# A change to a kernel

A Trainium2 kernel in Tile. Each change is traced through the code before it is run; then its result is given, and at the end why.

## The inputs

From the reference program:

~~~python
D_MODEL = 1024
BATCH = 1
SEQ = 2048
DEPTH = 1
CHUNK = 64
Q_BLOCK = 128
SB_HEAD_DIM = 64
SB_HEADS = (D_MODEL // 2) // SB_HEAD_DIM
SB_WIDTH = SB_HEADS * SB_HEAD_DIM
GLA_HEADS = 4
GLA_DV = (D_MODEL // 2) // GLA_HEADS
GLA_DK = GLA_DV // 2
GLA_VWIDTH = GLA_HEADS * GLA_DV
GLA_KWIDTH = GLA_HEADS * GLA_DK
GLA_GATE_RANK = 16
GLA_TAU = 16.0
MIX_WIDTH = SB_WIDTH + GLA_VWIDTH
D_FF = 2816
CONV_WIDTH = 3
N_MOD = 6
EPS = 1e-6
IN_SPLITS = (SB_WIDTH, SB_WIDTH, SB_WIDTH,
             GLA_KWIDTH, GLA_KWIDTH, GLA_VWIDTH,
             GLA_VWIDTH, GLA_GATE_RANK)
IN_WIDTH = sum(IN_SPLITS)
kernel_name = "hybrid_stickbreak_gla_convffn_adaln"
_drawn_inputs = setup_inputs
def setup_inputs(seed: int = 0) -> dict:
    key = jax.random.key(seed)
    ks = jax.random.split(key, 18)
    def nrm(k, shape, scale):
        return jax.random.normal(k, shape, jnp.float32) * scale
    L, D = DEPTH, D_MODEL
    return {
        "x": nrm(ks[0], (BATCH, SEQ, D), 1.0),
        "c": nrm(ks[1], (BATCH, D), 1.0),
        "w_ada": nrm(ks[2], (L, D, N_MOD * D), 0.5 * D ** -0.5),
        "b_ada": nrm(ks[3], (L, N_MOD * D), 0.01),
        "g_norm1": 1.0 + nrm(ks[4], (L, D), 0.02),
        "w_in": nrm(ks[5], (L, D, IN_WIDTH), D ** -0.5),
        "w_fg2": nrm(ks[6], (L, GLA_GATE_RANK, GLA_KWIDTH), GLA_GATE_RANK ** -0.5),
        "b_fg2": nrm(ks[7], (L, GLA_KWIDTH), 0.1),
        "g_gla_out": 1.0 + nrm(ks[8], (L, GLA_VWIDTH), 0.02),
        "w_out": nrm(ks[9], (L, MIX_WIDTH, D), MIX_WIDTH ** -0.5),
        "g_norm2": 1.0 + nrm(ks[10], (L, D), 0.02),
        "w_up": nrm(ks[11], (L, D, 2 * D_FF), D ** -0.5),
        "w_conv": nrm(ks[12], (L, CONV_WIDTH, 2 * D_FF), CONV_WIDTH ** -0.5),
        "b_conv": nrm(ks[13], (L, 2 * D_FF), 0.01),
        "w_down": nrm(ks[14], (L, D_FF, D), D_FF ** -0.5),
        "g_final": 1.0 + nrm(ks[15], (D,), 0.02),
    }
def setup_inputs(seed=0):
    import zlib
    import numpy as np
    out = dict(_drawn_inputs(seed))
    spreads = {}
    factors = {'b_ada': 2.767,
     'g_norm1': 2.809,
     'g_gla_out': 6.869,
     'g_norm2': 4.149,
     'b_conv': 22.0,
     'g_final': 8.244}
    for name, (base, spread) in spreads.items():
        noise = np.random.default_rng([zlib.crc32(name.encode()), seed]).standard_normal(out[name].shape)
        drawn = base * np.exp(spread * noise) if base else spread * noise
        out[name] = __import__('jax').numpy.asarray(drawn.astype(out[name].dtype))
    for name, factor in factors.items():
        out[name] = (out[name] * factor).astype(out[name].dtype)
    return out
~~~

## The kernel

This version passes the check below. Parts that the changes do not touch are left out, as marked.

~~~python
from contextlib import ExitStack
import concourse.bass as bass
import concourse.tile as tile
from concourse import mybir
from concourse._compat import with_exitstack
from concourse.masks import make_identity
F = mybir.dt.float32
R = mybir.dt.float32r
B16 = mybir.dt.bfloat16
AF = mybir.ActivationFunctionType
ALU = mybir.AluOpType
PSUM = bass.MemoryType.PSUM
DRAM = bass.MemoryType.DRAM
P = 128
T = 2048
D = 1024
KD = D // P
CH = 512
NCH = T // CH
H = 8
HD = 64
GH = 4
DFF = 2816
NF = DFF // P
EPS = 1e-6
BIG = -1.0e30
LEAD = 8
LATE = 2
ZA = 1
NZ = 2
NB = 3
WI = 5
ST = 24
FR = 1.5
FA = 6
NV = 5
NQ = 2
ADA = ((2,2,2,2,1,1,1,1,1,0,1),(1,1,1,1,1,1,0,0,0,0,0))
PREP = ((0,0,0,0,1,0,1,0,1,0,1),(1,0,1,0,1,1,0,0,0,0,0))
NAH = 3
NA = 2
C_Q, C_K, C_V, C_GQ, C_GK, C_GV, C_GG, C_GF = 0, 512, 1024, 1536, 1792, 2048, 2560, 3072
@with_exitstack
def hybrid_block(ctx, tc, x, c, w_ada, b_ada, g1, w_in, w_fg2, b_fg2, g_gla, w_out, g2,
                 w_up, w_conv, b_conv, w_down, g_fin, out):
    nc = tc.nc
    act, dve, pool, pe, dma = nc.scalar, nc.vector, nc.gpsimd, nc.tensor, nc.sync
    sto = nc.sync
    xf = x[0]
    of = out[0]
    w_ada, w_in, w_out, w_up, w_down = w_ada[0], w_in[0], w_out[0], w_up[0], w_down[0]
    w_adak = w_ada.rearrange("(k p) n -> p k n", p=P)
    w_ink = w_in.rearrange("(k p) n -> p k n", p=P)
    w_upk = w_up.rearrange("(k p) n -> p k n", p=P)
    def sb(stack, name, bufs, side=None):
        return stack.enter_context(tc.tile_pool(name=name, bufs=bufs, side=side, reuse_waits="tile"))
    def psp(stack, name, bufs, side=None):
        return stack.enter_context(tc.tile_pool(name=name, bufs=bufs, space=PSUM, side=side, reuse_waits="tile"))
    def f32(ap):
        return ap.bitcast(F)
    def transpose(o, i):
        pe.transpose(out=o, in_=i, identity=ident)
    const = ctx.enter_context(tc.tile_pool(name="const", bufs=1))
    dram = ctx.enter_context(tc.tile_pool(name="scratch", bufs=1, space=DRAM))
    def scratch(name, shape):
        return [dram.tile(shape, F, name=f"{name}{j}") for j in range(NCH)]
# ... lines 67 to 71 left out
    wo_s = [dram.tile([P, 2, D], F, name=f"wo_s{k}") for k in range(KD)]
    mg_hi, mg_lo = scratch("mg_hi", [512, CH]), scratch("mg_lo", [512, CH])
    x2_s = scratch("x2_s", [CH, D])
    mods = {n: dram.tile([P, D], F, name=f"mod_{n}") for n in ("a2", "s2", "gt1", "gt2")}
    h2_s = scratch("h2_s", [D, CH])
    t_s = [dram.tile([4, CH, CH], F, name=f"t_s{i}") for i in range(2)]
    hid_s = [dram.tile([DFF, 2, CH], F, name=f"hid_s{i}") for i in range(2)]
    ident = const.tile([P, P], F, name="ident")
    make_identity(nc, ident)
    ones = const.tile([P, P], F, name="ones")
    pool.memset(ones, 1.0)
    neghalf = const.tile([P, 4], F, name="neghalf")
    pool.memset(neghalf, -0.5)
    cols_a = const.tile([P, 36], F, name="cols_a")
    conv_w = const.tile([P, 3, 2 * NF], F, name="conv_w")
    conv_b = const.tile([P, 2 * NF], F, name="conv_b")
    sc = const.tile([P, KD], F, name="sc")
    def rstd_of(small, ss, n):
        w = ss.shape[-1]
        ms = small.tile([P, w], F, name="ms", tag=f"ms{w}")
        dve.tensor_scalar(out=ms, in0=ss, scalar1=1.0 / n, scalar2=EPS, op0=ALU.mult, op1=ALU.add)
        rs = small.tile([P, w], F, name="rs", tag=f"rs{w}")
        pool.tensor_tensor(out=rs, in0=ms, in1=neghalf[:, :w], op=ALU.pow)
        return rs
    def norm_mod(small, xt, ht, a_bc, s_bc, eng):
        ss = small.tile([P, 1], F, name="ss")
        act.activation(out=ht, in_=xt, func=AF.Square, accum_out=ss)
        rs = rstd_of(small, ss, D)
        dve.scalar_tensor_tensor(out=ht, in0=xt, scalar=rs[:, 0:1], in1=a_bc, op0=ALU.mult, op1=ALU.mult)
        eng.tensor_tensor(out=ht, in0=ht, in1=s_bc, op=ALU.add)
    def split_from_psum(hi, lo, ps):
        act.activation(out=hi, in_=ps, func=AF.Copy)
        dve.tensor_tensor(out=lo, in0=ps, in1=f32(hi), op=ALU.subtract)
# ... lines 105 to 109 left out
    hp0 = sb(hst, "hp0", 1)
    ps_mm = psp(bst, "ps_mm", 2, "right")
    ast = sb(binner, "ast", 2)
    small = sb(binner, "smallb", 2)
# ... lines 114 to 118 left out
    r0 = gone.tile([60, P], F, name="r0", tag="rows")
    dma.dma_start(out=r0[0:8], in_=c.rearrange("o (k p) -> (o k) p", p=P))
    cols_b = cols_a[:, 20:36].rearrange("p (i k) -> p i k", i=2)
    def silu_c():
        tp = ps_tp.tile([P, CH], F, name="tp")
        pe.transpose(out=tp[:, :8], in_=r0[0:8], identity=ident[:8, :8])
        dve.tensor_copy(out=cols_a[:, 0:8], in_=tp[:, :8])
        a = act.activation(out=sc, in_=cols_a[:, 0:8], func=AF.Sigmoid)
        return a, dve.tensor_tensor(out=sc, in0=sc, in1=cols_a[:, 0:8], op=ALU.mult)
    def other_cols():
        dma.dma_start(out=r0[32:36], in_=g_gla.rearrange("o (k p) -> (o k) p", p=P))
        dma.dma_start(out=r0[36:44], in_=g1.rearrange("o (k p) -> (o k) p", p=P))
        dma.dma_start(out=r0[44:60], in_=b_ada[:, 0:2 * D].rearrange("o (k p) -> (o k) p", p=P))
        tp = ps_tp.tile([P, CH], F, name="tp")
        pe.transpose(out=tp[:, :28], in_=r0[32:60], identity=ident[32:60, 32:60])
        dve.tensor_copy(out=cols_a[:, 8:36], in_=tp[:, :28])
    def ada_sum(m, acc):
        for k in range(KD):
            w = ast.tile([P, D], F, name="ast")
            dma.dma_start(out=w, in_=w_adak[:, k, m * D:(m + 1) * D])
            if k == 0:
                dve.tensor_scalar(out=acc, in0=w, scalar1=sc[:, 0:1], scalar2=None, op0=ALU.mult)
            else:
                dve.scalar_tensor_tensor(out=acc, in0=w, scalar=sc[:, k:k + 1], in1=acc, op0=ALU.mult, op1=ALU.add)
            if k % 2:
                yield
    def ada(m, plus, dst, g_row=None):
        bb = gone.tile([P, D], F, name="rowb")
# ... lines 147 to 149 left out
        for n in range(2):
            sl = slice(n * CH, (n + 1) * CH)
            ps = ps_mm.tile([P, CH], F, name="mm")
            pe.matmul(out=ps, lhsT=ones, rhs=acc[:, sl], start=True, stop=True)
            dve.scalar_tensor_tensor(out=dst[:, sl], in0=ps, scalar=plus, in1=bb[:, sl], op0=ALU.add, op1=ALU.add)
        if g_row is not None:
            gb = gone.tile([P, D], F, name="rowb")
            dma.dma_start(out=gb, in_=g_row.broadcast_to([P, D]))
            dve.tensor_tensor(out=dst, in0=dst, in1=gb, op=ALU.mult)
    ab1 = gone.tile([P, 2, KD], F, name="ab1")
    accs1 = []
    def ada_sums(part, between=()):
        for _ in ada_steps(part, between):
            pass
    def ada_steps(part, between=()):
        acc = gone.tile([P, 2, CH], F, name="la" if part else "mod")
        accs1.append(acc)
        af = acc.rearrange("p m n -> p (m n)")
        for k in range(KD):
# ... lines 169 to 173 left out
            else:
                dve.scalar_tensor_tensor(out=af, in0=w, scalar=sc[:, k:k + 1], in1=af, op0=ALU.mult, op1=ALU.add)
            if k % 2 and between:
                between[k // 2]()
            yield
    def ada_cols(part):
        acc = accs1[part]
        tp1 = ps_tp.tile([P, CH], F, name="tp")
        ks = slice(part * 4, part * 4 + 4)
        for m in range(2):
            for k in range(4):
                pe.matmul(out=tp1[:, m * 4 + k:m * 4 + k + 1], lhsT=acc[:, m, k * P:(k + 1) * P], rhs=ones[:, 0:1],
                          start=True, stop=True)
        tv = tp1[:, :8].rearrange("p (m k) -> p m k", m=2)
        dve.tensor_tensor(out=ab1[:, :, ks], in0=tv, in1=cols_b[:, :, ks], op=ALU.add)
        dve.scalar_tensor_tensor(out=ab1[:, 1, ks], in0=ab1[:, 1, ks], scalar=1.0,
                                 in1=cols_a[:, 12 + part * 4:16 + part * 4], op0=ALU.add, op1=ALU.mult)
    def ada_rest():
        for m, plus, name, g_row in ((2, 1.0, "gt1", None), (4, 1.0, "a2", g2[0:1, :]), (3, 0.0, "s2", None),
                                     (5, 1.0, "gt2", None)):
            t_ = gone.tile([P, D], F, name="mod")
            yield from ada(m, plus, t_, g_row)
            sto.dma_start(out=mods[name], in_=t_)
    def conv_cols():
        for j in range(4):
            yield
            rows = gone.tile([2 * NF, P], F, name="rows")
            src = b_conv[0] if j == 3 else w_conv[0, j]
            dma.dma_start(out=rows, in_=src.rearrange("(k p) -> k p", p=P))
            tpc = ps_tp.tile([P, CH], F, name="tp")
            pe.transpose(out=tpc[:, :2 * NF], in_=rows, identity=ident[:2 * NF, :2 * NF])
            dve.tensor_copy(out=conv_b if j == 3 else conv_w[:, j], in_=tpc[:, :2 * NF])
    suf = gone.tile([P, P], F, name="suf")
    pool.memset(suf, 1.0)
# ... lines 208 to 210 left out
    ind = gone.tile([P, 2], F, name="ind")
# ... lines 212 to 215 left out
    for i in range(2):
        s = gone.tile([P, 2, 256], F, name=f"state{i}")
        pool.memset(s, 0.0)
        states.append(s)
    def split(dst, src, lo_eng):
        n = src.shape[-1]
        act.activation(out=dst[:, 0:n], in_=src, func=AF.Copy)
        lo_eng.tensor_tensor(out=dst[:, n:2 * n], in0=src, in1=f32(dst[:, 0:n]), op=ALU.subtract)
    turn = [0]
    def w_block(c0):
        s = wst.tile([P, KD * P], F, name="wst")
        dma.dma_start(out=s.rearrange("p (k n) -> p k n", k=KD), in_=w_ink[:, :, c0:c0 + P])
        w = wr.tile([P, 2 * KD * P], R, name="wr")
        turn[0] += 1
        split(w, s, pool if turn[0] % 2 else dve)
        return [(w[:, k * P:(k + 1) * P], w[:, D + k * P:D + (k + 1) * P]) for k in range(KD)]
    def w_rows(c0, n, pl=None):
        step = D // n
        res = []
        for k0 in range(0, KD, step):
            s = pl.tile([P, D], F, name="ast") if pl else wst.tile([P, D], F, name="wst")
            dma.dma_start(out=s.rearrange("p (k n) -> p k n", k=step), in_=w_ink[:, k0:k0 + step, c0:c0 + n])
            w = wr.tile([P, 2 * D], R, name="wr")
            turn[0] += 1
            split(w, s, pool if turn[0] % 2 else dve)
            for i in range(step):
                res.append((w[:, i * n:(i + 1) * n], w[:, D + i * n:D + (i + 1) * n]))
        return res
    hs = {}
    xs = {}
    def norm_x(j, tt):
        xt = xp.tile([P, D], F, name="xt")
        dma.dma_start(out=xt, in_=xf[j * CH + tt * P:j * CH + (tt + 1) * P, :])
        junk = gone.tile([P, D], F, name="junk")
        ss = small.tile([P, 1], F, name="ss")
        act.activation(out=junk, in_=xt, func=AF.Square, accum_out=ss)
        rs = rstd_of(small, ss, D)
        dve.tensor_scalar(out=xt, in0=xt, scalar1=rs[:, 0:1], scalar2=None, op0=ALU.mult)
        xs[j, tt] = xt
    def turn_x(j, k):
        if k == 0:
            hp = hp1 if j % 2 else hp0
            hs[j] = (hp.tile([P, KD, CH], R, name="hh"), hp.tile([P, KD, CH], R, name="hl"))
        hh, hl = hs[j]
        tp = ps_tp.tile([P, CH], F, name="tp")
        for tt in range(4):
            transpose(tp[:, tt * P:(tt + 1) * P], xs[j, tt][:, k * P:(k + 1) * P])
        h = ev.tile([P, CH], F, name="eq")
# ... lines 264 to 268 left out
        act.activation(out=hh[:, k], in_=h, func=AF.Copy)
        (pool if k % 2 and j else dve).tensor_tensor(out=hl[:, k], in0=h, in1=f32(hh[:, k]), op=ALU.subtract)
    def col_mm(w, hs, ks=range(KD), ps=None):
        if ps is None:
            ps = ps_mm.tile([P, CH], F, name="mm")
        hh, hl = hs
        for k in ks:
            wh, wl = w[k]
            pe.matmul(out=ps, lhsT=wh, rhs=hh[:, k], start=k == 0, stop=False)
            pe.matmul(out=ps, lhsT=wh, rhs=hl[:, k], start=False, stop=False)
            pe.matmul(out=ps, lhsT=wl, rhs=hh[:, k], start=False, stop=k == KD - 1)
        return ps
    def row_mm(w, n, hs, tt, ks=range(KD), ps=None):
        if ps is None:
            ps = ps_mm.tile([P, CH], F, name="mm")
        hh, hl = hs
        sl = slice(tt * P, (tt + 1) * P)
        for k in ks:
            wh, wl = w[k]
            pe.matmul(out=ps[:, :n], lhsT=hh[:, k, sl], rhs=wh, start=k == 0, stop=False)
            pe.matmul(out=ps[:, :n], lhsT=hh[:, k, sl], rhs=wl, start=False, stop=False)
            pe.matmul(out=ps[:, :n], lhsT=hl[:, k, sl], rhs=wh, start=False, stop=k == KD - 1)
        return ps
    def gla_load(ti):
        j, tt = ti // 4, ti % 4
        tsl = slice(tt * P, (tt + 1) * P)
        gs = gl.tile([P, 1536], F, name="gs")
        dma.dma_start(out=gs, in_=g_s[j][tsl, :])
        qT = gl.tile([P, 2, P], F, name="qT")
        dma.dma_start(out=qT, in_=g_q[j].rearrange("(a p) t -> p a t", p=P)[:, :, tsl])
        return gs, qT
    def gla_tile(ti):
        j, tt = ti // 4, ti % 4
# ... lines 302 to 305 left out
        dp = ps_g.tile([P, CH], F, name="g")
# ... lines 307 to 309 left out
        ed = gl.tile([P, 260], F, name="ed")
        act.activation(out=ed, in_=dp[:, :260], func=AF.Exp, scale=1.0 / 16.0)
        kds = []
        for cc in range(2):
            kd = gl.tile([P, 256], F, name="kd")
            dve.scalar_tensor_tensor(out=kd, in0=ed[:, :256], scalar=ind[:, cc:cc + 1], in1=gs[:, 0:256],
                                     op0=ALU.mult, op1=ALU.mult)
            kds.append(kd)
        yield
        for cc in range(2):
            kv = ps_g.tile([P, CH], F, name="g")
# ... lines 321 to 333 left out
        op = ps_g.tile([P, CH], F, name="go", bufs=1)
# ... lines 335 to 338 left out
        sq = gl.tile([P, CH], F, name="sq", bufs=1)
        act.activation(out=sq, in_=op, func=AF.Square)
        ss = small.tile([P, 4], F, name="ss4")
# ... lines 342 to 348 left out
        tp = ps_tp.tile([P, CH], F, name="tp")
        for h in range(4):
            transpose(tp[:, h * P:(h + 1) * P], sq[:, h * P:(h + 1) * P])
        mh = gl.tile([P, CH], R, name="mh", bufs=1)
        ml = gl.tile([P, CH], R, name="ml", bufs=1)
        split_from_psum(mh, ml, tp)
        for t_, s_ in ((mh, mg_hi), (ml, mg_lo)):
            sto.dma_start(out=s_[j].rearrange("(h p) t -> p h t", p=P)[:, :, tsl],
                          in_=f32(t_.rearrange("p (h t) -> p h t", h=4)))
    def ev_tile(name, dt, n=CH):
        return ev.tile([P, n], dt, name=name)
    def prepare_w_out(k):
        s = wst.tile([P, D], F, name="wst")
        dma.dma_start(out=s, in_=w_out[k * P:(k + 1) * P, :])
        if not gate:
            gt = gone.tile([P, D], F, name="la")
            dma.dma_start(out=gt, in_=mods["gt1"])
            gate.append(gt)
        if k < 4:
            dve.tensor_tensor(out=s, in0=s, in1=gate[0], op=ALU.mult)
# ... lines 369 to 371 left out
        w = wr.tile([P, 2 * D], R, name="wr")
# ... lines 373 to 376 left out
    def gla_inputs(j, wq, wk, begun=None):
# ... lines 378 to 391 left out
        ps = ps_mm.tile([P, CH], F, name="mm")
        for k in range(KD):
            for i in range(2):
                pe.matmul(out=ps[:32], lhsT=wf[:, k], rhs=hs[j][i][:, k], start=k == 0 and i == 0,
                          stop=k == KD - 1 and i == 1)
        gf = gl.tile([33, CH], F, name="gf", bufs=1)
        pool.memset(gf[32:33], 1.0)
# ... lines 399 to 401 left out
        e1 = gone.tile([P, D], F, name="junk")
        la = gone.tile([P, D], F, name="la")
        for a in range(2):
            zp = ps_g.tile([P, CH], F, name="g")
# ... lines 406 to 408 left out
            act.activation(out=e1[:, a * CH:(a + 1) * CH], in_=zp, func=AF.Abs)
            zs.append(zp)
        act.activation(out=e1, in_=e1, func=AF.Exp, scale=-1.0)
        act.activation(out=e1, in_=e1, func=AF.Ln, bias=1.0)
        for a in range(2):
            sl = slice(a * CH, (a + 1) * CH)
            dve.scalar_tensor_tensor(out=la[:, sl], in0=zs[a], scalar=0.0, in1=e1[:, sl],
                                     op0=ALU.min, op1=ALU.subtract)
        sto.dma_start(out=g_s[j].rearrange("(a p) n -> p a n", p=P)[:, :, 1280:1536],
                      in_=la.rearrange("p (a n) -> p a n", a=4))
        yield
    def gla_rows(j, w, gated):
        for tt in range(4):
            ps = row_mm(w, CH, hs[j], tt)
            e = ev_tile("eq", F)
            if gated:
                act.activation(out=e, in_=ps, func=AF.Sigmoid)
                dve.tensor_tensor(out=e, in0=ps, in1=e, op=ALU.mult)
            else:
                act.activation(out=e, in_=ps, func=AF.Copy)
            c0 = 768 if gated else 256
            sto.dma_start(out=g_s[j][tt * P:(tt + 1) * P, c0:c0 + CH], in_=e)
            yield
# ... lines 432 to 445 left out
    def heads_v(j, w):
        for tt in range(4):
            ps = row_mm(w, CH, hs[j], tt)
            vt = ev.tile([P, H, 2, HD], R, name="vt", bufs=1)
            split_from_psum(vt[:, :, 0, :], vt[:, :, 1, :], ps.rearrange("p (h d) -> p h d", h=H))
            sto.dma_start(out=v_hl[j][tt * P:(tt + 1) * P], in_=f32(vt.rearrange("p h a d -> p h (a d)")))
            yield
    def prepare_h(j):
        for tt in range(4):
            norm_x(j, tt)
            yield
        for k in range(KD):
            turn_x(j, k)
            if k % 2:
                yield
    wf = gone.tile([P, KD, 32], R, name="wf")
    held_w = {}
    def fetch_gla():
        held_w["gla"] = [w_block(C_GQ), w_block(C_GQ + P)], w_rows(C_GK, 256)
    wfg = gone.tile([33, 256], F, name="wfg")
    def fetch_gf():
        dma.dma_start(out=wfg[0:16], in_=w_fg2[0])
        dma.dma_start(out=wfg[16:32], in_=w_fg2[0])
        dma.dma_start(out=wfg[32:33], in_=b_fg2)
        wfs = gone.tile([P, KD, 16], F, name="wfs", tag="rows")
        dma.dma_start(out=wfs, in_=w_ink[:, :, C_GF:C_GF + 16])
        act.activation(out=wf[:, :, 0:16], in_=wfs, func=AF.Copy)
        dve.tensor_tensor(out=wf[:, :, 16:32], in0=wfs, in1=f32(wf[:, :, 0:16]), op=ALU.subtract)
    def plan(half):
        def qk(b):
            return (lambda: w_block((C_Q if b < 4 else C_K) + (b % 4) * P), lambda j, w: heads_qk(j, w, b))
        res = [(fetch_gla, None), qk(0),
               (lambda: w_rows(C_GV, CH), lambda j, w: gla_rows(j, w, False)), qk(1),
               (lambda: w_rows(C_GG, CH), lambda j, w: gla_rows(j, w, True))]
        return res + [qk(b) for b in range(2, 7)] + [(lambda: w_rows(C_V, CH), heads_v), qk(7)]
    steps = [(half, i, f, m) for half in range(2) for i, (f, m) in enumerate(plan(half))]
    firsts = silu_c()
    stage = [hp1.tile([P, KD, CH], R, name=nm) for nm in ("hh", "hl")]
# ... lines 484 to 494 left out
    for tt, (pp, nm) in enumerate(((ps_g, "g"), (ps_g, "g"), (ps_g, "g"), (ps_g, "go"))):
        begun.append(row_mm(wk, 256, hs[0], tt, range(4), pp.tile([P, CH], F, name=nm, bufs=1 if nm == "go" else None)))
# ... lines 497 to 503 left out
    gla_run, gla_due, slot = [], [], 0
    def gla_step():
        for g in list(gla_run):
            if next(g, True):
                gla_run.remove(g)
        if gla_due and len(gla_run) < 3:
            if gla_skip[0] == 0:
                g = gla_tile(gla_due.pop(0))
                next(g)
                gla_run.append(g)
            gla_skip[0] = (gla_skip[0] + 1) % 2
    gla_skip = [0]
    for n, (half, i, _, products) in enumerate(steps):
        js = (2 * half, 2 * half + 1)
        w = fetched
        if i == 0:
# ... lines 520 to 528 left out
            continue
        if n + 1 < len(steps):
            fetched = steps[n + 1][2]()
        if i == 4:
# ... lines 533 to 537 left out
        for _ in range(PREP[half][i - 1]):
            prepare_w_out(wprep.pop(0))
        if half == 0 and i == 11:
            gate.clear()
        if half == 0 and i >= 5:
            next(convs, None)
        if half and i == 10:
            for m, f in ((w, products), (fetched, steps[n + 1][3])):
                for _ in f(2, m):
                    gla_step()
            break
        for j in js:
            if i >= 5:
                gla_step()
            for _ in products(j, w):
                if i == 10 or i == 4 and j == js[1]:
                    gla_step()
                    if j == js[1]:
                        next(coming, None)
            if i == 11 and j == js[0]:
                for _ in coming:
                    pass
    while gla_run or gla_due:
        gla_step()
    for _ in rest:
        pass
    assert not wprep
    def last_pieces():
        hh, hl = hs[3]
        for tt in range(4):
            sl = slice(tt * P, (tt + 1) * P)
            ps = ps_mm.tile([P, CH], F, name="mm")
# ... lines 570 to 575 left out
            vt = ev.tile([P, H, 2, HD], R, name="vt", bufs=1)
            split_from_psum(vt[:, :, 0, :], vt[:, :, 1, :], ps.rearrange("p (h d) -> p h d", h=H))
            dma.dma_start(out=v_hl[3][tt * P:(tt + 1) * P], in_=f32(vt.rearrange("p h a d -> p h (a d)")))
        ps = ps_mm.tile([P, CH], F, name="mm")
# ... lines 580 to 596 left out
    def open_pools():
        pools["wo"] = sb(dst, "wo", 1)
        pools["mixp"] = sb(dst, "mixp", 1)
        pools["xd"] = sb(dst, "xd", 2)
        pools["smalld"] = sb(dst, "smalld", 4)
        dconst = sb(dst, "dconst", 1)
        for n in ("a2", "s2"):
            pools[n] = dconst.tile([P, D], F, name=n)
        pools["av"] = psp(vps, "ps_av", NA, "right")
    def swap_pools():
        fps.close()
        pools["t2"] = psp(aps, "ps_t2", 1)
        pools["o"] = psp(aps, "ps_o", 1)
    def turn_tile():
        turns[0] += 1
        return pools["t2" if "t2" in pools and turns[0] % 3 == 0 else "t"].tile([P, CH], F, name="tr")
    turns = [0]
    w_o = {}
    def load_w_out(k):
        w = pools["wo"].tile([P, 2, D], R, name=f"wo{k}")
        dma.dma_start(out=f32(w), in_=wo_s[k])
        w_o[k] = w[:, 0], w[:, 1]
    def load_mods():
        for n in ("a2", "s2"):
            dma.dma_start(out=pools[n], in_=mods[n])
    mixed = {}
    def out_proj_load(j, tt):
        tsl = slice(tt * P, (tt + 1) * P)
        xt = pools["xd"].tile([P, D], F, name="xt")
        dma.dma_start(out=xt, in_=xf[j * CH + tt * P:j * CH + (tt + 1) * P, :])
        parts = []
        for nm, s_ in (("mgh", mg_hi), ("mgl", mg_lo)):
            t_ = pools["mixp"].tile([P, 4, P], R, name=nm, bufs=2)
            dma.dma_start(out=f32(t_), in_=s_[j].rearrange("(k p) t -> p k t", p=P)[:, :, tsl])
            parts.append(t_)
        return xt, parts
    def out_proj_mm(j, tt, xt, parts, acc, order, tail):
        tsl = slice(tt * P, (tt + 1) * P)
        for n in range(2):
            sl = slice(n * CH, (n + 1) * CH)
            ps = acc()
            for i, k in enumerate(order):
                wh, wl = w_o[k]
                mh, ml = (m[:, tsl] for m in mixed[j, k]) if k < 4 else (m[:, k - 4] for m in parts)
                pe.matmul(out=ps, lhsT=mh, rhs=wh[:, sl], start=i == 0, stop=False)
                pe.matmul(out=ps, lhsT=mh, rhs=wl[:, sl], start=False, stop=False)
                pe.matmul(out=ps, lhsT=ml, rhs=wh[:, sl], start=False, stop=i == len(order) - 1)
                if i < len(order) - 1:
                    yield
            tail.insert(0, lambda ps=ps, sl=sl: dve.tensor_tensor(out=xt[:, sl], in0=ps, in1=xt[:, sl], op=ALU.add))
            yield
    def out_proj_tail(j, tt, xt):
        tsl = slice(tt * P, (tt + 1) * P)
        ht = pools["xd"].tile([P, D], F, name="ht", bufs=1)
        ss = pools["smalld"].tile([P, 1], F, name="ss")
        rs = pools["smalld"].tile([P, 1], F, name="rs")
        def square():
            dma.dma_start(out=x2_s[j][tsl, :], in_=xt)
            act.activation(out=ht, in_=xt, func=AF.Square, accum_out=ss)
        def mean():
            dve.tensor_scalar(out=ss, in0=ss, scalar1=1.0 / D, scalar2=EPS, op0=ALU.mult, op1=ALU.add)
        def root():
            pool.tensor_tensor(out=rs, in0=ss, in1=neghalf[:, :1], op=ALU.pow)
        def scale(sl):
            dve.scalar_tensor_tensor(out=ht[:, sl], in0=xt[:, sl], scalar=rs[:, 0:1], in1=pools["a2"][:, sl], op0=ALU.mult,
                                     op1=ALU.mult)
        def shift(sl):
            pool.tensor_tensor(out=ht[:, sl], in0=ht[:, sl], in1=pools["s2"][:, sl], op=ALU.add)
        def turn(g):
            tp = turn_tile()
            for i in range(4):
                k = 4 * g + i
                transpose(tp[:, i * P:(i + 1) * P], ht[:, k * P:(k + 1) * P])
            held[g] = tp
        def parts(g):
            eh = pools["xd"].tile([P, CH], F, name="eh", bufs=1)
            act.activation(out=eh, in_=held[g], func=AF.Copy)
            held[g] = eh
        def store(g):
            dma.dma_start(out=h2_s[j].rearrange("(k p) t -> p k t", p=P)[:, 4 * g:4 * g + 4, tsl],
                          in_=held[g].rearrange("p (k t) -> p k t", k=4))
        held = {}
        res = [square, mean, root]
        lo, hi = slice(0, CH), slice(CH, D)
        res += [lambda: scale(lo), lambda: (scale(hi), shift(lo)), lambda: shift(hi), lambda: turn(0), lambda: parts(0),
                lambda: (store(0), turn(1)), lambda: parts(1), lambda: store(1)]
        return res
    asb, aps, fps, vps = ExitStack(), ExitStack(), ExitStack(), ExitStack()
    ps_z = psp(aps, "ps_z", NZ)
    pools["t"] = psp(aps, "ps_t", 2)
    pools["av"] = psp(fps, "ps_av0", 2)
    st = asb
    kv = sb(st, "kv", 3, "right")
    qp = sb(st, "qp", NQ, "right")
    omp = sb(st, "omp", 6, "right")
    bp = sb(st, "bp", NB, "right")
    aone = sb(st, "aone", 1, "right")
    pools["at"] = sb(st, "at", NAH, "right")
    pools["mixe"] = sb(st, "mixe", 1, "right")
    identb = aone.tile([P, P], B16, name="identb")
    dve.tensor_copy(out=identb, in_=ident)
    zeros = aone.tile([P, 1], F, name="zeros")
    pool.memset(zeros, 0.0)
    mask = aone.tile([P, P], B16, name="mask")
# ... lines 701 to 705 left out
    def fetch(u):
        j, h, ci = units[u]
        if ci == j:
            qh = qp.tile([P, CH], R, name="qh")
            ql = qp.tile([HD, CH], R, name="ql")
            for t_, s_ in ((qh[0:64], q_hi), (qh[64:128], q_hi), (ql, q_lo)):
                dma.dma_start(out=f32(t_), in_=s_[j][h * 64:(h + 1) * 64, :])
            qs[j, h] = qh, ql
        kts[u] = kv.tile([P, CH], R, name="kt")
        dma.dma_start(out=f32(kts[u]), in_=k_hl[ci][h])
        vts[u] = kv.tile([P, 4, P], R, name="vt", bufs=NV)
        dma.dma_start(out=f32(vts[u]), in_=v_hl[ci][:, h, :].rearrange("(s p) d -> p s d", p=P))
    def score(n):
# ... lines 719 to 725 left out
        z = ps_z.tile([P, CH], F, name="z")
# ... lines 727 to 732 left out
    def weigh(n):
        u, r = divmod(n, 4)
        j, h, ci = units[u]
        diag = ci == j
        z, w = zs.pop(n)
        if r == 0:
            bts[u] = bp.tile([P, 4, CH], F, name="bt")
        b1 = bts[u][:, r, :w]
        om = omp.tile([P, CH + 1], F, name="om")
# ... lines 742 to 755 left out
        oms[n] = om
        oms.pop(n - 4, None)
    def turned(n):
        u, s = divmod(n, 4)
        j, h, ci = units[u]
        rmin = min(s, 2) if ci == j else 0
        tr = turn_tile()
        for r in range(rmin, 4):
            transpose(tr[:, r * P:(r + 1) * P], bts[u][:, r, s * P:(s + 1) * P])
        ah = pools["at"].tile([P, CH], R, name="ah")
        al = pools["at"].tile([P, CH], R, name="al")
        vs = slice(rmin * P, CH)
        split_from_psum(ah[:, vs], al[:, vs], tr[:, vs])
        trs[n] = ah, al, vs
    def value(n):
        u, s = divmod(n, 4)
        j, h, ci = units[u]
        first, last = ci == j and s == 0, ci == 0 and s == 3
        if first:
            avs[h] = pools["av"].tile([P, CH], F, name="av")
        av = avs[h]
        ah, al, vs = trs.pop(n)
        pe.matmul(out=av[:, vs], lhsT=vts[u][:, s], rhs=ah[:, vs], start=first, stop=False)
        pe.matmul(out=av[:, vs], lhsT=vts[u][:, s], rhs=al[:, vs], start=False, stop=last)
        if not last:
            return
        ob = (h % 2) * 64
        if h % 2 == 0:
            avs["sum"] = pools["at"].tile([P, CH], F, name="osum", bufs=1)
# ... lines 785 to 787 left out
        if h % 2:
            b = h // 2
            mx = pools["mixp" if j % 2 else "mixe"]
            sh = mx.tile([P, CH], R, name=f"sh{b}")
            sl_ = mx.tile([P, CH], R, name=f"sl{b}")
            act.activation(out=sh, in_=osum, func=AF.Copy)
            dve.tensor_tensor(out=sl_, in0=osum, in1=f32(sh), op=ALU.subtract)
            mixed[j, b] = sh, sl_
    def project(j, tail, order):
        nxt = out_proj_load(j, 0)
        for tt in range(4):
            cur = nxt
            if tt < 3:
                nxt = out_proj_load(j, tt + 1)
            yield from out_proj_mm(j, tt, *cur, lambda: pools["o"].tile([P, CH], F, name="o"), order, tail)
            tail.extend(out_proj_tail(j, tt, cur[0]))
    N = 4 * len(units)
    last_step = N + LEAD + LATE
    work, rate, credit, tail = last_pieces(), FR, 0.0, []
    open_at, start = None, -1
    for u in range((FA + 3) // 4):
        fetch(u)
    for n in range(last_step):
        if (n + FA) % 4 == 0 and (n + FA) // 4 < len(units):
            fetch((n + FA) // 4)
        if work is None and open_at is None:
            bst.close()
            open_pools()
            open_at = n
        if open_at is not None and len(w_o) < KD and (n - open_at) % WI == 0:
            load_w_out((len(w_o) + 4) % KD)
            if len(w_o) == KD:
                load_mods()
        if n < N:
            score(n)
        if 0 <= n - ZA < N:
            weigh(n - ZA)
        if tail:
            tail.pop(0)()
        v = n - LEAD
        if 0 <= v < N:
            turned(v)
        v -= LATE
        if 0 <= v < N:
            value(v)
            u, s = divmod(v, 4)
            j, h, ci = units[u]
            if h == H - 1 and ci == 0 and s == 3 and j < NCH - 1:
                if j == 0:
                    assert open_at is not None
                    swap_pools()
                for _ in work or ():
                    pass
                start = n + (ST if j == 0 else 0)
                work, nxt_work = None, project(j, tail, (4, 5, 6, 7, 0, 1, 2, 3))
                credit, rate = 0.0, 64.0 / (4 * H * (j + 2) - 8 - start + n)
        if n == start:
            work = nxt_work
        credit += rate
        while credit >= 1.0:
            credit -= 1.0
            if work is not None and next(work, True):
                work = None
    for _ in work or ():
        pass
    while tail:
        tail.pop(0)()
    nxt = out_proj_load(NCH - 1, 0)
    HT = T // 2
    KH = KD // 2
    est = ExitStack()
    asb.close()
    h2x = sb(est, "h2x", 1, "right")
    wua = sb(est, "wua", 6, "right")
    ring = sb(est, "ring", 10, "right")
    def raw(src):
        t_ = ring.tile([P, CH], F, name="ring")
        if src is not None:
            dma.dma_start(out=t_ if len(src.shape) == 2 else t_.rearrange("p (k n) -> p k n", k=src.shape[1]), in_=src)
        return t_
    def combine(a, b, op):
        t_ = raw(None)
        dve.tensor_tensor(out=t_, in0=a, in1=b, op=op)
        return t_
    def parts(t_, src, eng):
        act.activation(out=t_[:, 0], in_=src, func=AF.Copy)
        eng.tensor_tensor(out=t_[:, 1], in0=src, in1=f32(t_[:, 0]), op=ALU.subtract)
        return t_
    h2 = [[None] * KH for _ in range(7)]
    def h2_tile(i, k):
        return (h2x if i < 3 else h2y).tile([P, 2, CH], R, name=f"h2_{i}_{k}")
    def h2_block(half, i, k):
        return h2_s[2 * half + i % 2][(k + KH * (i // 2)) * P:(k + KH * (i // 2) + 1) * P, :]
    def make_t(half, k):
        b11, b12, b21, b22 = (raw(h2_block(half, i, k)) for i in range(4))
        t3 = combine(b22, b12, ALU.subtract)
        t2 = combine(t3, b11, ALU.add)
        t1 = combine(b12, b11, ALU.subtract)
        t4 = combine(b21, t2, ALU.subtract)
        for i, t_ in enumerate((t1, t2, t3, t4)):
            if half or i > 1:
                dma.dma_start(out=t_s[half][i][k * P:(k + 1) * P, :], in_=t_)
        return b11, t2, t1
    def load_h2(half, i, k, eng):
        src = h2_block(half, {0: 0, 4: 2, 5: 3}[i], k) if i in (0, 4, 5) else \
            t_s[half][{1: 1, 2: 0, 3: 2, 6: 3}[i]][k * P:(k + 1) * P, :]
        h2[i][k] = parts(h2_tile(i, k), raw(src), eng)
    def load_up(f):
        return [raw(w_upk[:, KH * (i % 2):KH * (i % 2) + KH, (NF * (i // 2) + f) * P:(NF * (i // 2) + f + 1) * P])
                for i in range(4)]
    def make_up(raws, res):
        a11, a12, a21, a22 = raws
        def put(src, eng):
            res.append(parts((wua if len(res) < 3 else wub[0]).tile([P, 2, CH], R, name="wu"), src, eng))
        put(a11, pool)
        s1 = combine(a21, a22, ALU.add)
        s2 = combine(s1, a11, ALU.subtract)
        put(s2, pool)
        put(s1, pool)
        yield
        s3 = combine(a11, a21, ALU.subtract)
        s4 = combine(a12, s2, ALU.subtract)
        put(s3, pool)
        yield
        put(a12, pool)
        yield
        put(s4, pool)
        put(a22, pool)
        yield
    def product(ps, i, w, begin, end=False):
        for k in range(KH):
            sl = slice(k * P, (k + 1) * P)
            pe.matmul(out=ps, lhsT=w[i][:, 0, sl], rhs=h2[i][k][:, 0], start=begin and k == 0, stop=False, skip_group_check=not begin)
            pe.matmul(out=ps, lhsT=w[i][:, 0, sl], rhs=h2[i][k][:, 1], start=False, stop=False, skip_group_check=not begin)
            pe.matmul(out=ps, lhsT=w[i][:, 1, sl], rhs=h2[i][k][:, 0], start=False, stop=k == KH - 1, skip_group_check=not begin)
    def add(res, ps, other):
        dve.tensor_tensor(out=res, in0=ps, in1=other, op=ALU.add)
    vps.close()
    wub = []
    ps_u = [psp(est, "ps_v0", 1, "right")]
    w_next = []
    made = make_up(load_up(0), w_next)
    ahead = [nxt, out_proj_load(NCH - 1, 1)]
    for k in range(KH):
        for i, t_ in enumerate(make_t(0, k)):
            h2[i][k] = parts(h2_tile(i, k), t_, dve if i % 2 else pool)
        if k == 0:
            next(made)
    rest = []
    accs_o = iter([lambda: pools["o"].tile([P, CH], F, name="o"), lambda: ps_z.tile([P, CH], F, name="z"),
                   lambda: ps_z.tile([P, CH], F, name="z")] * 3)
    for tt in range(4):
        cur = ahead.pop(0)
        first = []
        for _ in out_proj_mm(NCH - 1, tt, *cur, lambda: next(accs_o)(), (4, 5, 6, 7, 0, 1, 2, 3), first):
            for step in first:
                step()
            first.clear()
            if rest:
                rest.pop(0)()
        rest.extend(out_proj_tail(NCH - 1, tt, cur[0]))
        if tt < 2:
            ahead.append(out_proj_load(NCH - 1, tt + 2))
    while len(rest) > 5:
        rest.pop(0)()
    val0 = ps_u[0].tile([P, HT], F, name="v")
    product(val0[:, 0:CH], 0, w_next, True)
    for step in rest[:2]:
        step()
    product(val0[:, CH:], 1, w_next, True)
    for step in rest[2:]:
        step()
    aps.close()
    dst.close()
    h2y = sb(est, "h2y", 1)
    wub.append(sb(est, "wub", 6))
    eone = sb(est, "eone", 1)
    cst = ExitStack()
    cv = sb(cst, "cv", 2)
    ups = ExitStack()
    ps_u += [psp(ups, f"ps_u{i}", 1) for i in range(3)]
    halo = eone.tile([P, 2 * NF, 2], F, name="halo")
    def conv(col, ps, name, half):
        cvt = cv.tile([P, HT], F, name=name)
        w0, w1, w2 = (conv_w[:, i, col:col + 1] for i in range(3))
        act.activation(out=cvt, in_=ps, func=AF.Identity, scale=w2, bias=conv_b[:, col:col + 1])
        dve.scalar_tensor_tensor(out=cvt[:, 1:], in0=ps[:, :HT - 1], scalar=w1, in1=cvt[:, 1:],
                                 op0=ALU.mult, op1=ALU.add)
        dve.scalar_tensor_tensor(out=cvt[:, 2:], in0=ps[:, :HT - 2], scalar=w0, in1=cvt[:, 2:],
                                 op0=ALU.mult, op1=ALU.add)
        if half:
            dve.scalar_tensor_tensor(out=cvt[:, 0:2], in0=halo[:, col], scalar=w0, in1=cvt[:, 0:2],
                                     op0=ALU.mult, op1=ALU.add)
            dve.scalar_tensor_tensor(out=cvt[:, 0:1], in0=halo[:, col, 1:2], scalar=w1, in1=cvt[:, 0:1],
                                     op0=ALU.mult, op1=ALU.add)
        else:
            dve.tensor_copy(out=halo[:, col], in_=ps[:, HT - 2:])
        return cvt
    def gate_step(half, f, cval, gate):
        cgate = conv(NF + f, gate, "cgate", half)
        yield
        act.activation(out=cgate, in_=cgate, func=AF.Silu)
        dve.tensor_tensor(out=cval, in0=cval, in1=cgate, op=ALU.mult)
        dma.dma_start(out=hid_s[half][f * P:(f + 1) * P].rearrange("p a t -> p (a t)"), in_=cval)
        yield
    passes = ((0, 0), (0, 1), (1, 1), (1, 0))
    w_d = [{}, {}]
    hids = {}
    spot = [0]
    gates = {}
    def prep_down(p, f):
        half, n = passes[p]
        for i, pl in enumerate((wua, wub[0])):
            t_ = pl.tile([P, 2, CH], R, name="wu")
            hids[p, f, i] = parts(t_, raw(hid_s[half][f * P:(f + 1) * P, i]), dve)
        if f not in w_d[n] or p == 3:
            r = raw(w_down[f * P:(f + 1) * P, n * CH:(n + 1) * CH])
            pool.tensor_tensor(out=r, in0=r, in1=gates["gt2"][:, n * CH:(n + 1) * CH], op=ALU.mult)
            i = spot[0] % 28
            spot[0] += 1
            w_d[n][f] = parts(h2_tile(i // 4, i % 4), r, pool)
    coming = iter(())
    for k in range(KH):
        for i in (3, 4):
            load_h2(0, i, k, dve if i % 2 else pool)
    if True:
        for _ in made:
            pass
    for k in range(KH):
        for i in (5, 6):
            load_h2(0, i, k, dve if i % 2 else pool)
    before, val_next = iter(()), val0
    for n in range(2 * NF):
        half, f = divmod(n, NF)
        w, w_next = w_next, []
        s = n % 2
        val = val_next
        gate = ps_u[2 * s + 1].tile([P, HT], F, name="g")
        a, b, c_, d_ = val[:, 0:CH], val[:, CH:], gate[:, 0:CH], gate[:, CH:]
        raws = load_up((f + 1) % NF) if n + 1 < 2 * NF else None
        made = make_up(raws, w_next) if raws else iter(())
        if n == 2 * NF - 1:
            gates["gt2"] = eone.tile([P, D], F, name="gt2")
            dma.dma_start(out=gates["gt2"], in_=mods["gt2"])
        def swap(i, now=None):
            if half == 0 and (f == NF - 1 if now is None else now):
                for k in range(KH):
                    load_h2(1, i, k, pool if k % 2 else dve)
        p1, u2 = (cv.tile([P, CH], F, name=nm, bufs=1) for nm in ("p1", "u2"))
        act.activation(out=p1, in_=a, func=AF.Copy)
        next(before, None)
        if n:
            product(b, 1, w, True)
        next(made, None)
        swap(1)
        next(before, None)
        product(d_, 2, w, True)
        add(u2, b, p1)
        next(made, None)
        swap(2)
        product(c_, 3, w, True)
        next(made, None)
        swap(3)
        add(b, d_, u2)
        u3 = cv.tile([P, CH], F, name="u3", tag="p1", bufs=1)
        add(u3, c_, u2)
        act.activation(out=c_, in_=u3, func=AF.Copy)
        add(d_, d_, u3)
        if n + 1 < 2 * NF:
            val_next = ps_u[2 * (1 - s)].tile([P, HT], F, name="v")
            product(val_next[:, 0:CH], 0, w_next, True)
            swap(0, f == NF - 2)
        next(made, None)
        product(a, 4, w, False)
        swap(4)
        if n == 2 * NF - 1:
            prep_down(0, 0)
        product(b, 5, w, False)
        swap(5)
        cval = conv(f, val, "cval", half)
        if n == 2 * NF - 1:
            prep_down(0, 1)
        product(c_, 6, w, False)
        swap(6)
        if half == 0 and f in (4, 7, 10, 13):
            make_t(1, (f - 4) // 3)
        before = gate_step(half, f, cval, gate)
    for _ in before:
        pass
    cst.close()
    ups.close()
    with est as st:
        yp = sb(st, "yp", 1)
        smalle = sb(st, "smalle", 4)
        gfin = yp.tile([P, D], F, name="gfin")
        dma.dma_start(out=gfin, in_=g_fin.rearrange("(o d) -> o d", o=1).broadcast_to([P, D]))
        pds = [ps_u[0], psp(st, "ps_d", 1)]
        groups = [(0, 1, 2)] + [(i, i + 1) for i in range(3, NF - 3, 2)] + [(NF - 3, NF - 2, NF - 1)]
        todo = [(p, f) for p in range(4) for f in range(NF)][2:]
        done = 2
        for p, (half, n) in enumerate(passes):
            nsl = slice(n * CH, (n + 1) * CH)
            if p % 2 == 0:
                ys, sums = {}, {}
            acc = {}
            for g in groups:
                while todo and done < p * NF + g[-1] + 4:
                    prep_down(*todo.pop(0))
                    done += 1
                for tt in range(8):
                    if g[0] == 0:
                        if tt < 2:
                            t_ = pds[0].tile([P, HT], F, name="v") if tt == 0 else t_
                            acc[tt] = t_[:, tt * CH:(tt + 1) * CH]
                        else:
                            acc[tt] = pds[1].tile([P, CH], F, name=f"d{tt}")
                    ps = acc[tt]
                    tsl = slice(tt % 4 * P, (tt % 4 + 1) * P)
                    for f in g:
                        hd, w = hids[p, f, tt // 4], w_d[n][f]
                        pe.matmul(out=ps, lhsT=hd[:, 0, tsl], rhs=w[:, 0], start=f == 0, stop=False)
                        pe.matmul(out=ps, lhsT=hd[:, 0, tsl], rhs=w[:, 1], start=False, stop=False)
                        pe.matmul(out=ps, lhsT=hd[:, 1, tsl], rhs=w[:, 0], start=False, stop=f == NF - 1)
                    if g[-1] < NF - 1:
                        continue
                    rows = slice((tt % 4) * P, (tt % 4 + 1) * P)
                    y = yp.tile([P, CH], F, name=f"y{tt}") if p % 2 == 0 else raw(None)
                    x2 = raw(x2_s[2 * half + tt // 4][rows, nsl])
                    dve.tensor_tensor(out=y, in0=ps, in1=x2, op=ALU.add)
                    junk = x2
                    ss = smalle.tile([P, 1], F, name=f"ss{tt}") if p % 2 == 0 else smalle.tile([P, 1], F, name="ss")
                    act.activation(out=junk, in_=y, func=AF.Square, accum_out=ss)
                    if p % 2 == 0:
                        ys[tt], sums[tt] = y, ss
                        continue
                    dve.tensor_tensor(out=ss, in0=ss, in1=sums[tt], op=ALU.add)
                    rs = rstd_of(smalle, ss, D)
                    t0 = half * HT + tt * P
                    for m, t_ in ((n, y), (1 - n, ys[tt])):
                        msl = slice(m * CH, (m + 1) * CH)
                        dve.scalar_tensor_tensor(out=t_, in0=t_, scalar=rs[:, 0:1], in1=gfin[:, msl], op0=ALU.mult,
                                                 op1=ALU.mult)
                        dma.dma_start(out=of[t0:t0 + P, msl], in_=t_)
_INS = ['x', 'c', 'w_ada', 'b_ada', 'g_norm1', 'w_in', 'w_fg2', 'b_fg2', 'g_gla_out', 'w_out', 'g_norm2',
        'w_up', 'w_conv', 'b_conv', 'w_down', 'g_final']
_OUTS = [((1, T, D), 'float32')]
def kernel(**inputs):
    import numpy as _np
    import concourse.bacc as _bacc
    from concourse.bass_utils import run_bass_kernel_spmd as _run
    nc = _bacc.Bacc("TRN2", target_bir_lowering=False, num_devices=1)
    arrays, args = {}, []
    for name in _INS:
        a = _np.ascontiguousarray(inputs[name])
        arrays[f"in_{name}_dram"] = a
        args.append(nc.dram_tensor(f"in_{name}_dram", a.shape, mybir.dt.from_np(a.dtype), kind="ExternalInput").ap())
    for i, (shape, dtype) in enumerate(_OUTS):
        dt = mybir.dt.from_np(_np.dtype(dtype))
        args.append(nc.dram_tensor(f"out_{i}_dram", shape, dt, kind="ExternalOutput").ap())
    with tile.TileContext(nc) as tc:
        hybrid_block(tc, *args)
    r = _run(nc, [arrays], core_ids=[0])
    return r.results[0]["out_0_dram"]
~~~

## The check

Each version is built for the chip and then run in the instruction-level simulator with its race detector on. The run must end, and the outputs must be finite and agree with the reference within bounds. A version can fail by a data race, a semaphore race, a deadlock, NaN or inf, wrong values, a read of memory that it has not written, or a refusal by the build. The simulator fills memory that was never written with NaN and refuses most reads of bytes that still belong to an earlier tile. Tile gives a tile its slot at its first write; tiles of one tag take their slots in the order in which the code first writes them, while other ready work may be reordered; a deadlock over slots is found when the kernel is built. The race detector takes semaphore waits and drains, with what follows from them, as order. Queue order serves between TensorE's matmuls and transposes, except in the row-tile case below; on another engine it does not order a compute instruction's write after an earlier compute instruction's read, whatever the distance. It also counts as data races, when nothing orders them, two engines on one PSUM bank and 32-partition quadrant, reads included; two matmuls from different row tiles of one tiling mode into one bank and quadrant; and two Pool instructions in which different Q7 cores both read or both write the same 16 partitions, the cores being counted from each operand's start partition. A wait on an engine's compute instruction covers its earlier compute instructions. Most reads of SBUF or PSUM bytes last written under another tensor's name are refused, padding included.

## Change 1, to the kernel above

~~~diff
--- before.py
+++ after.py
@@ -858,10 +858,15 @@
     est = ExitStack()
     asb.close()
     h2x = sb(est, "h2x", 1, "right")
-    wua = sb(est, "wua", 6, "right")
-    ring = sb(est, "ring", 10, "right")
+    wua = sb(est, "wua", 1, "right")
+    ring = sb(est, "ring", 1, "right")
+    spots = {}
+    def in_turn(pl, n, shape, dt):
+        i = spots.get(pl.name, 0)
+        spots[pl.name] = (i + 1) % n
+        return pl.tile(shape, dt, name=f"{pl.name}{i}")
     def raw(src):
-        t_ = ring.tile([P, CH], F, name="ring")
+        t_ = in_turn(ring, 10, [P, CH], F)
         if src is not None:
             dma.dma_start(out=t_ if len(src.shape) == 2 else t_.rearrange("p (k n) -> p k n", k=src.shape[1]), in_=src)
         return t_
@@ -898,7 +903,7 @@
     def make_up(raws, res):
         a11, a12, a21, a22 = raws
         def put(src, eng):
-            res.append(parts((wua if len(res) < 3 else wub[0]).tile([P, 2, CH], R, name="wu"), src, eng))
+            res.append(parts(in_turn(wua if len(res) < 3 else wub[0], 6, [P, 2, CH], R), src, eng))
         put(a11, pool)
         s1 = combine(a21, a22, ALU.add)
         s2 = combine(s1, a11, ALU.subtract)
@@ -960,7 +965,7 @@
     aps.close()
     dst.close()
     h2y = sb(est, "h2y", 1)
-    wub.append(sb(est, "wub", 6))
+    wub.append(sb(est, "wub", 1))
     eone = sb(est, "eone", 1)
     cst = ExitStack()
     cv = sb(cst, "cv", 2)
@@ -998,7 +1003,7 @@
     def prep_down(p, f):
         half, n = passes[p]
         for i, pl in enumerate((wua, wub[0])):
-            t_ = pl.tile([P, 2, CH], R, name="wu")
+            t_ = in_turn(pl, 6, [P, 2, CH], R)
             hids[p, f, i] = parts(t_, raw(hid_s[half][f * P:(f + 1) * P, i]), dve)
         if f not in w_d[n] or p == 3:
             r = raw(w_down[f * P:(f + 1) * P, n * CH:(n + 1) * CH])
~~~

### Trace

1. The hunks, in order.
 - Hunk 1: `wua` goes from 6 buffers to 1 and `ring` from 10 to 1. A counter table `spots` and `in_turn` are added, which gives each tile the name pool name + index, index cycling modulo n. `raw` now takes `in_turn(ring, 10, [P, CH], F)`: names ring0 to ring9.
 - Hunk 2: `put` in `make_up` takes its tile from `in_turn(..., 6, ...)`: names wua0 to wua5 or wub0 to wub5.
 - Hunk 3: `wub` goes from 6 buffers to 1.
 - Hunk 4: `prep_down` takes its two tiles through `in_turn(pl, 6, ...)`.
 - No PSUM bank, explicit semaphore, shape, engine or operand range changes.

2. Space. `ring` held 10 x 512 x 4 = 20480 bytes per partition under one tag; it now holds ten tags of one 2048-byte slot, again 20480. `wua` and `wub` stay at 6 x 4096 = 24576 each. The total is unchanged.

3. Names. A tile's tag follows its name: the kernel holds `d2` to `d7` alive together in the one-buffer pool `ps_d` that way. So ring0 to ring9 are ten separate tags of one slot each. The key `pl.name` relies on the pool object keeping its name; no printed line shows that attribute, and the finding below does not rest on it.

4. What differs in slot rules. Before, a new `ring` tile could take any of ten slots that had been released. Now ring tile number m can only take the slot of tile m-10, and its first write waits until every access of tile m-10 is done. The question is whether any ring tile is still to be read when the tenth tile after it is first written. If that reader needs the new tile, there is a cycle.

5. First trips, from the first use of `ring`. Uses count from 0, since `spots` is empty.
 - `made = make_up(load_up(0), w_next)`: the argument is evaluated at once, so `load_up(0)` makes four tiles: a11 = R0, a12 = R1, a21 = R2, a22 = R3. The generator body has not started, so none of them has been read.
 - The line `ahead = [nxt, out_proj_load(NCH - 1, 1)]` uses `xd` and `mixp`, not `ring`.
 - `make_t(0, 0)`: four blocks b11 = R4, b12 = R5, b21 = R6, b22 = R7. Then t3 = R8, t2 = R9, t1 = R10, t4 = R11.
 - After the inner loop, `if k == 0: next(made)`: `put(a11, pool)`, then `s1 = combine(a21, a22, ALU.add)` with s1 = R12, and s2 = R13.

6. Slots of those. R10 (t1) falls on ring0, held by a11. R11 (t4) falls on ring1, held by a12. R12 (s1) falls on ring2, held by a21. R13 (s2) falls on ring3, held by a22.

7. Test on s1. `combine` does `t_ = raw(None)` and `dve.tensor_tensor(out=t_, in0=a, in1=b, op=op)`. For s1 the output is R12 in ring2, and `in0` is a21, which is R2 in ring2. R12 gets its slot only once R2 is released, and R2's release depends on all its accessors. This very instruction is one, and `s3 = combine(a11, a21, ALU.subtract)` is another. The instruction therefore waits for itself. No reordering helps: the cycle has a single instruction in it.

8. Could the builder take it as an in-place operation? The code makes two different tiles of the same tag. The second is not a view of the first, and a21 is read again by s3 afterwards, so overwriting it would also be wrong. The release of a21 comes after s3 in any case, and s3 follows s1 through `next(made)`. The wait cannot be met.

9. The same on t1. R10 waits for a11, whose readers are `put(a11, pool)`, s2 and s3. s2 is `combine(s1, a11, ...)`, so it needs s1, which is stuck. Then t1 is stuck, and with it `parts` of t1 and t4 = R11, which waits for a12. A second chain, independent of step 7, reaches the same end.

10. Why the earlier form got through the same place. Live tiles before t1 are a11, a12, a21, a22, b11, b12, b21, b22, t3, t2: ten. b22 is last read by t3, so its slot comes free and t1 takes it. Free choice among slots covered this; fixed turns do not. That resolves the count of 12 against 10.

11. A middle and a later trip. In an ordinary loop trip: four raws, then s1, s2, s3, s4, eight tiles, all read before two more are made; that fits. At n = 20, `swap(0, ...)` adds R8 to R11 after s3 and after `put(a12, pool)`, so a11 and a12 are finished; it fits. At n = 21, `swap(1)` makes R6 to R9 between the first and second `next(made)`. Then s3 = R10 falls on a11's slot while reading a11: the same self-wait again.

12. `wub` turns. Four tiles per f: W0 to W3 for factors 3 to 6, then W4 to W7. W7 falls on W1, factor 4, which is read by `product(a, 4, w, False)` just after the fourth `next(made)`. That product does not need W7, so `put(a22, pool)` merely waits. `wua` takes three per f against six, so A6 follows the last use of A0. Both close.

13. `prep_down`: one `wua` and one `wub` tile per (p, f), consumed in order of f by groups of two or three; their releases come in order, so turns match the former rotation. The ring tiles there are read directly after their load.

14. Left out in part: `ada`, `ada_steps`, `gla_inputs`, `gla_tile`, `heads_qk`, `last_pieces`, `prepare_w_out`, `score`, `turn_x`, `value`, `weigh`. They run before `ring` opens or use other pools, so the finding does not rest on them.

15. Weighing. Space, names and operands are legal, and slot reuse stays guarded by waits, so no race or stale read arises first. The certain fault is s1 needing the slot of its own input a21, with t1 blocked behind a11 beside it. A deadlock over slots is found when the kernel is built, so the forecast is a deadlock reported there, before any simulated value.

Verdict before the run: it deadlocks (chance of passing: 3 in 100).

### Result

The version deadlocked.

~~~text
DeadlockException: Deadlock detected!
Tile ring2_13607 (needed by I-13608, InstTensorTensor from kernel.py::875) is waiting for a slot of tag 'ring2' (without tag= or offset=, a tile's tag is its name) of pool 'ring' (bufs=1); all of that tag's slots are held by ring2_13567.
Tile ring4_13617 (needed by I-13618, InstDMACopy from kernel.py::871) is waiting for a slot of tag 'ring4' (without tag= or offset=, a tile's tag is its name) of pool 'ring' (bufs=1); all of that tag's slots are held by ring4_13577.
Tile ring5_13619 (needed by I-13620, InstDMACopy from kernel.py::871) is waiting for a slot of tag 'ring5' (without tag= or offset=, a tile's tag is its name) of pool 'ring' (bufs=1); all of that tag's slots are held by ring5_13579.
Tile ring6_13621 (needed by I-13622, InstDMACopy from kernel.py::871) is waiting for a slot of tag 'ring6' (without tag= or offset=, a tile's tag is its name) of pool 'ring' (bufs=1); all of that tag's slots are held by ring6_13581.
Tile ring0_13589 (needed by I-13590, InstTensorTensor from kernel.py::875) is waiting for a slot of tag 'ring0' (without tag= or offset=, a tile's tag is its name) of pool 'ring' (bufs=1); all of that tag's slots are held by ring0_13563.
Tile ring1_13591 (needed by I-13592, InstTensorTensor from kernel.py::875) is waiting for a slot of tag 'ring1' (without tag= or offset=, a tile's tag is its name) of pool 'ring' (bufs=1); all of that tag's slots are held by ring1_13565.
If the tiles on a line above must be live at the same time, raise bufs= for their tag or give some of them another tag.
  line 1152, in kernel: with tile.TileContext(nc) as tc:
~~~

## Trying a fix

Step 7 found it: `ring2_13607` is s1, and its holder `ring2_13567` is a21, which s1 reads. Step 9 covers `ring0_13589`, t1, held by `ring0_13563`, a11. Turns must therefore be split by lifetime inside ten slots; step 11's later trip needs the same.

~~~diff
--- before.py
+++ after.py
@@ -862,15 +862,16 @@
     ring = sb(est, "ring", 1, "right")
     spots = {}
-    def in_turn(pl, n, shape, dt):
-        i = spots.get(pl.name, 0)
-        spots[pl.name] = (i + 1) % n
-        return pl.tile(shape, dt, name=f"{pl.name}{i}")
-    def raw(src):
-        t_ = in_turn(ring, 10, [P, CH], F)
+    def in_turn(pl, n, shape, dt, name=None):
+        name = name or pl.name
+        i = spots.get(name, 0)
+        spots[name] = (i + 1) % n
+        return pl.tile(shape, dt, name=f"{name}{i}")
+    def raw(src, up=False):
+        t_ = in_turn(ring, 5, [P, CH], F, "up" if up else "ring")
         if src is not None:
             dma.dma_start(out=t_ if len(src.shape) == 2 else t_.rearrange("p (k n) -> p k n", k=src.shape[1]), in_=src)
         return t_
-    def combine(a, b, op):
-        t_ = raw(None)
+    def combine(a, b, op, up=False):
+        t_ = raw(None, up)
         dve.tensor_tensor(out=t_, in0=a, in1=b, op=op)
         return t_
@@ -885,12 +886,16 @@
         return h2_s[2 * half + i % 2][(k + KH * (i // 2)) * P:(k + KH * (i // 2) + 1) * P, :]
     def make_t(half, k):
-        b11, b12, b21, b22 = (raw(h2_block(half, i, k)) for i in range(4))
-        t3 = combine(b22, b12, ALU.subtract)
-        t2 = combine(t3, b11, ALU.add)
-        t1 = combine(b12, b11, ALU.subtract)
-        t4 = combine(b21, t2, ALU.subtract)
-        for i, t_ in enumerate((t1, t2, t3, t4)):
+        def keep(i, t_):
             if half or i > 1:
                 dma.dma_start(out=t_s[half][i][k * P:(k + 1) * P, :], in_=t_)
+            return t_
+        b22 = raw(h2_block(half, 3, k))
+        b12 = raw(h2_block(half, 1, k))
+        t3 = keep(2, combine(b22, b12, ALU.subtract))
+        b11 = raw(h2_block(half, 0, k))
+        t2 = keep(1, combine(t3, b11, ALU.add))
+        t1 = keep(0, combine(b12, b11, ALU.subtract))
+        b21 = raw(h2_block(half, 2, k))
+        keep(3, combine(b21, t2, ALU.subtract))
         return b11, t2, t1
     def load_h2(half, i, k, eng):
@@ -899,5 +904,5 @@
         h2[i][k] = parts(h2_tile(i, k), raw(src), eng)
     def load_up(f):
-        return [raw(w_upk[:, KH * (i % 2):KH * (i % 2) + KH, (NF * (i // 2) + f) * P:(NF * (i // 2) + f + 1) * P])
+        return [raw(w_upk[:, KH * (i % 2):KH * (i % 2) + KH, (NF * (i // 2) + f) * P:(NF * (i // 2) + f + 1) * P], True)
                 for i in range(4)]
     def make_up(raws, res):
@@ -907,10 +912,10 @@
         put(a11, pool)
         s1 = combine(a21, a22, ALU.add)
-        s2 = combine(s1, a11, ALU.subtract)
+        s2 = combine(s1, a11, ALU.subtract, True)
         put(s2, pool)
         put(s1, pool)
         yield
         s3 = combine(a11, a21, ALU.subtract)
-        s4 = combine(a12, s2, ALU.subtract)
+        s4 = combine(a12, s2, ALU.subtract, True)
         put(s3, pool)
         yield
~~~

Long-lived a11, a12, a21, a22, s2, s4 take five turns; s4 lands on finished a11, and the next a11 on a12. The other five turns hold brief tiles; in `make_t` t1 lands on b22, b21 on b12, t4 on t3, whose store is already issued. Space stays ten 2048-byte slots. `wub` still has its wait on factor 4, which `product` resolves independently. The reordered loads and swap trips are the remaining risk, judged small. Chance of passing: 88 in 100.

The patched version passed the check.

The run confirms that split turns close the fault within the same ten slots; the patched version was not run on a chip. For the check, the patch cures the fault and keeps every pool in fixed turns. It gives up the former order of loads and stores in `make_t`: b11 and b21 are now loaded later. No run tested the two rings apart from that reordering. By the count both are needed: in the former order with five turns t2 would take the slot of b11, which it reads, and with one set of ten turns s1 would still take the slot of a21.

## Why change 1 failed

The deciding rule is Tile's release, which depends on all accessors of a tile, together with a tag of one slot: the next tile of that tag can start only after the last read of the one before. Before the change the same `combine` lines were protected by free choice among ten slots of one tag: b22, read only by t3, was free when t1 needed a slot.

On a chip. The build stops while the instructions are being ordered, so no program exists and nothing reaches a chip.

The trace in hindsight. Step 7 decided it, and its counts in steps 5 and 6 hold when recounted.

Step 9 is false in "A second chain, independent of step 7": the chain it gives runs t1, a11, s2, s1, so it rests on the s1 block of step 7.

Step 11's second self-wait (s3 as R10 at n = 21) follows from the code, but no run reached it. In the patched version s3 takes a turn of the short-lived five, and a11 stands in the other five.

The result settles step 3's doubt about `pl.name`: the names ring0, ring1, ring2, ring4, ring5 and ring6 appear. The patched version keeps the one-buffer `wua` and `wub` in turns of six and passes, in line with step 12. No step rested on left-out lines.

To carry over. When a pool of n slots under one tag becomes n tags of one slot used in turn, check that no reader of a tile needs the n-th following tile, whether as its own output, through data or through other waits for slots. A reader that stands later in the code but does not need that tile, and that no fixed order of an engine or tag, barrier or control-flow block holds behind its first write, only delays that write, as with the `wub` tile of step 12.
